# A change to a kernel

A Trainium2 kernel in Tile. Each change is traced through the code before it is run; then its result is given, and at the end why.

## The inputs

From the reference program:

~~~python
D_MODEL = 1024
BATCH = 1
SEQ = 256
DEPTH = 2
HEAD_DIM = 64
MOBA_HEADS = 4
DIFF_HEADS = 4
DSA_HEADS = 4
DIFF_V_DIM = 2 * HEAD_DIM
IDX_HEADS = 8
IDX_DIM = 64
MOBA_BLOCK = 256
MOBA_TOPK = 3
DSA_TOPK_MAX = 256
ROPE_THETA = 10000.0
EPS = 1e-6
Q_BLOCK = 128
MOBA_Q_CHUNK = 32
D_FF = -(-8 * D_MODEL // (3 * 256)) * 256
MOBA_W = MOBA_HEADS * HEAD_DIM
DIFF_QK_W = DIFF_HEADS * 2 * HEAD_DIM
DIFF_V_W = DIFF_HEADS * DIFF_V_DIM
DSA_W = DSA_HEADS * HEAD_DIM
IDX_Q_W = IDX_HEADS * IDX_DIM
MIX_W = MOBA_W + DIFF_V_W + DSA_W
IN_COLS = 3 * MOBA_W + 2 * DIFF_QK_W + DIFF_V_W + 3 * DSA_W + IDX_Q_W + IDX_DIM + IDX_HEADS
kernel_name = "hybrid_moba_diff_dsa_block"
_drawn_inputs = setup_inputs
def setup_inputs(seed: int = 0) -> dict:
    key = jax.random.key(seed)
    ks = jax.random.split(key, 12)
    f32 = jnp.float32
    def nrm(k, shape, scale):
        return jax.random.normal(k, shape, f32) * scale
    return {
        "x": nrm(ks[0], (BATCH, SEQ, D_MODEL), 1.0),
        "attn_norm_g": 1.0 + nrm(ks[1], (DEPTH, D_MODEL), 0.05),
        "w_in": nrm(ks[2], (DEPTH, D_MODEL, IN_COLS), D_MODEL ** -0.5),
        "q_norm_g": 1.0 + nrm(ks[3], (DEPTH, 3, HEAD_DIM), 0.05),
        "k_norm_g": 1.0 + nrm(ks[4], (DEPTH, 3, HEAD_DIM), 0.05),
        "diff_lambda": nrm(ks[5], (DEPTH, 4, HEAD_DIM), 0.1),
        "diff_subln_g": 1.0 + nrm(ks[6], (DEPTH, DIFF_V_DIM), 0.05),
        "w_out": nrm(ks[7], (DEPTH, MIX_W, D_MODEL), MIX_W ** -0.5),
        "ffn_norm_g": 1.0 + nrm(ks[8], (DEPTH, D_MODEL), 0.05),
        "w_gate": nrm(ks[9], (DEPTH, D_MODEL, D_FF), D_MODEL ** -0.5),
        "w_up": nrm(ks[10], (DEPTH, D_MODEL, D_FF), D_MODEL ** -0.5),
        "w_down": nrm(ks[11], (DEPTH, D_FF, D_MODEL), D_FF ** -0.5),
    }
def setup_inputs(seed=0):
    import zlib
    import numpy as np
    out = dict(_drawn_inputs(seed))
    spreads = {}
    factors = {}
    for name, (base, spread) in spreads.items():
        noise = np.random.default_rng([zlib.crc32(name.encode()), seed]).standard_normal(out[name].shape)
        drawn = base * np.exp(spread * noise) if base else spread * noise
        out[name] = __import__('jax').numpy.asarray(drawn.astype(out[name].dtype))
    for name, factor in factors.items():
        out[name] = (out[name] * factor).astype(out[name].dtype)
    return out
~~~

## The kernel

This version passes the check below. Parts that the changes do not touch are left out, as marked.

~~~python
import math
from contextlib import ExitStack
import concourse.bass as bass
import concourse.tile as tile
from concourse import mybir
from concourse.masks import make_identity
from concourse._compat import with_exitstack
F32 = mybir.dt.float32
F32R = mybir.dt.float32r
AF = mybir.ActivationFunctionType
OP = mybir.AluOpType
AX = mybir.AxisListType
P = 128
D = 1024
KT = D // P
S = 256
NT = S // P
HD = 64
DFF = 2816
FC = 256
NFC = DFF // FC
EPS = 1e-6
NEG = -1.0e30
NEG_IDX = -3.0e38
TOPK = S // 4
CHUNKS = {
# ... lines 27 to 35 left out
PIECE = 1024
X_FIRST = {0: [(0, 0), (1, 0)], 1: [(0, 1), (1, 1)]}
OUT_ORDER = [(0, 1), (6, 7), (2, 3), (4, 5)]
LOG=[];NAMES=[]
class Slots:
    def __init__(self, tiles):
        self.free = [(0.0, n, t) for n, t in enumerate(tiles)]
        self.index = {id(t): n for n, t in enumerate(tiles)}
    def put(self, tile_, when):
        self.free.append((when, self.index[id(tile_)], tile_))
class Event:
    def __init__(self, count=1):
        self.count, self.time = count, 0.0
    def done(self, when):
        self.count -= 1
        self.time = max(self.time, when)
class Timeline:
    LATENCY = 200.0
    SPARE = 1500.0
    SAME = {"PE": 0.0, "DMA": 0.0, "ACT": 130.0, "DVE": 120.0, "POOL": 95.0}
    def __init__(self):
        self.clock = {e: 0.0 for e in self.SAME}
        self.threads = []
        self.seq = 0
    def spawn(self, gen, rank, when=0.0):
        self.seq += 1
        th = {"gen": gen, "rank": rank, "seq": self.seq, "t": when, "eng": None, "req": None}
        self._advance(th, None)
    def _advance(self, th, value):
        try:
            th["req"] = th["gen"].send(value)
        except StopIteration:
            if th in self.threads:
                self.threads.remove(th)
            return
        if th not in self.threads:
            self.threads.append(th)
    def _rank(self, th):
        r = th["rank"]
        return (r() if callable(r) else r, th["seq"])
    def run(self):
        while self.threads:
            best = None
            for th in self.threads:
                kind, arg = th["req"]
                if kind == "wait":
                    if arg.count > 0:
                        continue
                    cand = (max(th["t"], arg.time), 0, self._rank(th), None)
                elif kind == "get":
                    if not arg.free:
                        continue
                    cand = (max(th["t"], min(arg.free)[0]), 0, self._rank(th), None)
                else:
                    opts = []
                    for eng, ns, emit in arg:
                        lat = self.SAME[eng] if eng == th["eng"] else self.LATENCY
                        start = max(self.clock[eng], th["t"] + (lat if th["eng"] else 0.0))
                        opts.append((start + ns, start, eng, ns, emit))
                    end, start, eng, ns, emit = min(
                        opts, key=lambda o: o[0] + (self.SPARE if o[2] == "DVE" else 0.0)
                    )
                    cand = (start, 1, self._rank(th), (end, eng, emit))
                if best is None or cand[:3] < best[0][:3]:
                    best = (cand, th)
            assert best is not None, "threads wait on each other"
            (start, is_op, _, act_), th = best
            if is_op:
                end, eng, emit = act_
                LOG.append((eng,self.clock[eng],end-[o for o in th["req"][1] if o[0]==eng][0][1],end,th["gen"].__name__,getattr(th["gen"].gi_yieldfrom,"__name__",""),len(NAMES)))
                emit()
                LOG[-1]+=(len(NAMES),)
                self.clock[eng] = end
                th["t"], th["eng"] = end, eng
                self._advance(th, end)
            else:
                kind, arg = th["req"]
                if kind == "wait":
                    if arg.time > th["t"]:
                        th["eng"] = "any"
                    th["t"] = max(th["t"], arg.time)
                    self._advance(th, None)
                else:
                    got = min(arg.free)
                    arg.free.remove(got)
                    if got[0] > th["t"]:
                        th["eng"] = "any"
                    th["t"] = max(th["t"], got[0])
                    self._advance(th, got[2])
@with_exitstack
def hybrid_block(
# ... lines 127 to 132 left out
    k_norm_g: bass.AP,
    diff_lambda: bass.AP,
    diff_subln_g: bass.AP,
    w_out: bass.AP,
    ffn_norm_g: bass.AP,
    w_gate: bass.AP,
    w_up: bass.AP,
# ... lines 140 to 143 left out
):
    nc = tc.nc
    class Wrap:
        def __init__(self,e): self.e=e
        def __getattr__(self,k):
            f=getattr(self.e,k)
            def g(*a,**kw):
                r=f(*a,**kw); NAMES.append(r.ins.name if hasattr(r,'ins') else getattr(r,'name',None)); return r
            return g if callable(f) else f
    class WN:
        def __getattr__(self,k):
            v=getattr(tc.nc,k)
            return Wrap(v) if k in('tensor','vector','scalar','gpsimd','sync') else v
    nc0=nc
    nc = WN()
    depth = w_in.shape[0]
    x_in = x_in[0]
    out = out[0]
    sb = ctx.enter_context(tc.tile_pool(name="sb", bufs=1))
    ps = ctx.enter_context(tc.tile_pool(name="ps", bufs=1, space=bass.MemoryType.PSUM))
    ctx.enter_context(tc.manual_schedule())
    uid = [0]
    def tile_(shape, dtype=F32, tag="t", own=True):
        uid[0] += 1
        name = f"{tag}_{uid[0]}"
        return sb.tile(shape, dtype, tag=name if own else tag, name=name)
    banks = []
    for n in range(8):
        banks.append(ps.tile([P, 512], F32, tag=f"bank{n}", name=f"bank{n}"))
    def slots(n, shape, tag):
        return Slots([tile_(shape, tag=tag) for _ in range(n)])
    def A(n, emit, sbuf=False, ap=0):
        return ("op", [("ACT", n / 1.2 + (94 if sbuf else 51) + 93 * ap, emit)])
    def V(n, emit, fast=False, ap=0):
        return ("op", [("DVE", n / (1.92 if fast else 0.96) + 66 + 61 * ap, emit)])
    def G(ns, emit):
        return ("op", [("POOL", ns, emit)])
    def T(ns, emit):
        return ("op", [("PE", ns, emit)])
    def copy_op(dst, src, n, sbuf=False, scale=None):
        ap = 0 if scale is None else 1
        def on_act():
            if scale is None:
                nc.scalar.activation(dst, src, AF.Copy)
            else:
                nc.scalar.activation(dst, src, AF.Copy, scale=scale)
        def on_dve():
            if scale is None:
                nc.vector.tensor_copy(dst, src)
            else:
                nc.vector.tensor_scalar_mul(dst, src, scale)
        a = A(n, on_act, sbuf, ap)[1]
        d = V(n, on_dve, sbuf, ap)[1]
        return ("op", a + d)
    tl = Timeline()
    BANK = Slots(banks)
    xt = [tile_([P, D], tag="x") for t in range(NT)]
    x_ready = [[Event(), Event()] for t in range(NT)]
    ident = tile_([P, P], tag="ident")
    make_identity(nc0, ident)
    ngr = 2 * depth * KT + depth
    grows = tile_([ngr, P], tag="grows")
    gcol = tile_([P, ngr], tag="gcol")
    ropes = tile_([P, NT, 2, HD], tag="ropes")
    gqk = tile_([P, 2, depth * 3 * HD], tag="gqk")
    pens = tile_([P, 2, S], tag="pens")
    nhalf = tile_([P, 8], tag="nhalf")
    nc.gpsimd.memset(nhalf, -0.5)
    warm = tile_([P, 1], tag="warm")
    nlam = tile_([P, depth], tag="nlam")
    lsum = tile_([P, 2 * depth], tag="lsum")
    RAW = slots(3, [P, 2048], "raw")
    HL = Slots([tuple(tile_([P, 2048], F32R, tag=f"w{e}") for e in "hl") for _ in range(4)])
    W2 = slots(4, [P, 512], "w2")
    QR = slots(3, [P, 8, HD], "qr")
    SM = slots(2, [P, 3 * P], "sm")
    PP = slots(5, [P, 3 * P], "p")
    ATT = Slots(["a", "b", "c"])
    PT = slots(8, [P, 3 * P], "pT")
    SMALL = slots(24, [P, 8], "small")
    hT = tuple(tile_([P, KT, S], F32R, tag=f"h{e}") for e in "HL")
    mT = tuple(tile_([P, KT, S], F32R, tag=f"m{e}") for e in "HL")
    mH, mL = mT
    rc = tile_([P, NT, 6, HD], tag="rc")
    rs = tile_([P, NT, 6, HD], tag="rs")
    iqT = tile_([P, 4, S], tag="iqT")
    ikT = tile_([P, 1, S], tag="ikT")
    sqT, skT = tile_([P, 2, S], tag="sqT"), tile_([P, 2, S], tag="skT")
    mqT, mkT = sqT, skT
    sv, mv = [[tile_([P, 256], tag="v") for t in range(NT)] for _ in range(2)]
    dv = [tile_([P, 512], tag="dv") for t in range(NT)]
    sco = [tile_([P, S], tag="sco") for t in range(NT)]
    iws = [tile_([P, 8], tag="iw") for t in range(NT)]
    rx = [tile_([P, 1], tag="rx") for t in range(NT)]
    ss2 = [tile_([P, 2], tag="ss2") for t in range(NT)]
    rq = {k: [tile_([P, 8], tag="rq") for t in range(NT)] for k in "dsm"}
    se4 = {k: [tile_([P, 4], tag="se") for t in range(NT)] for k in "sm"}
    def heads(ap):
        return ap.rearrange("p (h d) -> p h d", d=HD)
    def kspan(t):
        return P * (t + 1)
    def toks(t):
        return slice(t * P, (t + 1) * P)
    def causal_pen(t):
        return pens[:, 0, S - kspan(t) :]
    def bcast(ap, n):
        return ap.unsqueeze(2).to_broadcast([P, ap.shape[1], n])
    def quarters(b):
        return b.rearrange("p (k q) -> p k q", q=P)
    def load_cols(src, kts, c0, c1):
        w = c1 - c0
        n = len(kts) * w
        def dma(raw):
            nc.sync.dma_start(
                raw[:, :n].rearrange("p (k c) -> p k c", c=w),
                src[kts[0] * P : (kts[-1] + 1) * P, c0:c1].rearrange("(k p) c -> p k c", p=P),
            )
        return n, w, dma
    def load_gu(l, fc, kts):
        n = len(kts) * 2 * FC
        def dma(raw):
            rv = raw[:, :n].rearrange("p (k s c) -> p k s c", s=2, c=FC)
            for s, w in enumerate((w_gate, w_up)):
                nc.sync.dma_start(
                    rv[:, :, s, :],
                    w[l, kts[0] * P : (kts[-1] + 1) * P, fc * FC : (fc + 1) * FC].rearrange(
                        "(k p) c -> p k c", p=P
                    ),
                )
        return n, 2 * FC, dma
    lo4, hi4 = [0, 1, 2, 3], [4, 5, 6, 7]
    def chunk_units(l, name):
        if l == 0 and name == "idx":
            return [[0, 1], [2, 3], hi4]
        if CHUNKS[name][1] - CHUNKS[name][0] <= 256:
            return [lo4 + hi4]
        return [lo4, hi4]
    plan = []
    for l in range(depth):
        for name in CHUNKS:
            c0, c1 = CHUNKS[name]
            for kts in chunk_units(l, name):
                plan.append(((l, name, kts[0]), load_cols(w_in[l], kts, c0, c1)))
        for kts in OUT_ORDER:
            plan.append(((l, "out", kts[0]), load_cols(w_out[l], kts, 0, D)))
# ... lines 289 to 296 left out
    units = {
        key: {"n": n, "w": w, "dma": dma, "raw": Event(), "ready": Event(),
              "h": [Event() for _ in range(0, n, PIECE)]}
        for key, (n, w, dma) in plan
    }
    ahead = [0]
    def load_thread():
        for n, u in enumerate(units.values()):
            if n in X_FIRST:
                for t, hf in X_FIRST[n]:
                    cs = slice(512 * hf, 512 * hf + 512)
                    e = yield (
                        "op",
                        [("DMA", 750.0, lambda: nc.sync.dma_start(xt[t][:, cs], x_in[toks(t), cs]))],
                    )
                    x_ready[t][hf].done(e + 2000.0)
            raw = yield ("get", RAW)
            u["tile"] = raw
            t = yield ("op", [("DMA", u["n"] * 512 / 350.0, lambda: u["dma"](raw))])
            u["raw"].done(t + 2000.0)
    def pieces(n):
        return [slice(c, min(c + PIECE, n)) for c in range(0, n, PIECE)]
    def high_thread():
        for u in units.values():
            yield ("wait", u["raw"])
            u["hl"] = yield ("get", HL)
            for n, cs in enumerate(pieces(u["n"])):
                t = yield copy_op(u["hl"][0][:, cs], u["tile"][:, cs], cs.stop - cs.start, True)
                u["h"][n].done(t)
    def low_thread():
        for u in units.values():
            for n, cs in enumerate(pieces(u["n"])):
                yield ("wait", u["h"][n])
                (h, lo), raw = u["hl"], u["tile"]
                t = yield V(
                    cs.stop - cs.start,
                    lambda: nc.vector.tensor_sub(lo[:, cs], raw[:, cs], h[:, cs].bitcast(F32)),
                )
            RAW.put(raw, t)
            ahead[0] += 1
            u["ready"].done(t)
    def split_rank():
        return 5 if ahead[0] < 2 else 60
    def weight(*key):
        u = units[key]
        yield ("wait", u["ready"])
        n, w = u["n"], u["w"]
        return [v[:, :n].rearrange("p (k c) -> p k c", c=w) for v in u["hl"]]
    def drop(t, *key):
        ahead[0] -= 1
        HL.put(units[key]["hl"], t)
    def mm3(o, aT, kt, tok, w, k, cols, start, stop):
        aH, aL = aT
        wH, wL = w
        n = cols.stop - cols.start
        def emit():
            nc.tensor.matmul(o, aH[:, kt, tok], wH[:, k, cols], start=start, stop=False)
            nc.tensor.matmul(o, aH[:, kt, tok], wL[:, k, cols], start=False, stop=False)
            nc.tensor.matmul(o, aL[:, kt, tok], wH[:, k, cols], start=False, stop=stop)
        return T(3 * (max(n, 256) / 2.4 + 3), emit)
    def rsqrt_mean(dst, ssum, n, inv):
        yield G(170, lambda: nc.gpsimd.tensor_scalar(dst, ssum, inv, EPS, op0=OP.mult, op1=OP.add))
        return (
            yield G(
                290 + 166 * n, lambda: nc.gpsimd.tensor_tensor(dst, dst, nhalf[:, :n], op=OP.pow)
            )
        )
    def transposes(pairs):
        def emit():
            for o, i in pairs:
                nc.tensor.transpose(o, i, ident)
        return T(109 * len(pairs), emit)
    def norm_thread(t, hf, g0, ready):
        yield ("wait", x_ready[t][hf])
        bank = yield ("get", BANK)
        b = quarters(bank)
        yield transposes(
            [(b[:, j, :], xt[t][:, (4 * hf + j) * P : (4 * hf + j + 1) * P]) for j in range(4)]
        )
        xg = yield ("get", W2)
        xv = quarters(xg)
        g = gcol[:, g0 + 4 * hf : g0 + 4 * hf + 4]
        e = yield V(512, lambda: nc.vector.tensor_mul(xv, b, bcast(g, P)), ap=1)
        BANK.put(bank, e)
        ks = slice(4 * hf, 4 * hf + 4)
        h, lo = hT[0][:, ks, toks(t)], hT[1][:, ks, toks(t)]
        yield copy_op(h, xv, 512, True)
        e = yield V(512, lambda: nc.vector.tensor_sub(lo, xv, h.bitcast(F32)))
        W2.put(xg, e)
        ready.done(e)
    def square_thread(t, hf, both):
        yield ("wait", x_ready[t][hf])
        junk = yield ("get", W2)
        e = yield A(
            512,
            lambda: nc.scalar.activation(
                junk, xt[t][:, 512 * hf : 512 * hf + 512], AF.Square,
                accum_out=ss2[t][:, hf : hf + 1],
            ),
            True, 1,
        )
        W2.put(junk, e)
        both.done(e)
    def rx_thread(t, both, ready):
        yield ("wait", both)
        s = ss2[t]
        yield G(170, lambda: nc.gpsimd.tensor_add(s[:, 0:1], s[:, 0:1], s[:, 1:2]))
        e = yield from rsqrt_mean(rx[t], s[:, 0:1], 1, 1.0 / D)
        ready.done(e)
    def norm(g0):
        h_ready = [[Event(), Event()] for t in range(NT)]
        r_ready = [Event() for t in range(NT)]
        for t in range(NT):
            both = Event(2)
            for hf in range(2):
                tl.spawn(norm_thread(t, hf, g0, h_ready[t][hf]), 0)
                tl.spawn(square_thread(t, hf, both), 1)
            tl.spawn(rx_thread(t, both, r_ready[t]), 1)
        return h_ready, r_ready
    def residual_thread(t, hf, bank, done, ready, last):
        cs = slice(512 * hf, 512 * hf + 512)
        yield ("wait", done)
        e = yield V(512, lambda: nc.vector.tensor_add(xt[t][:, cs], xt[t][:, cs], bank))
        BANK.put(bank, e)
        ready.done(e)
        if last:
            yield ("op", [("DMA", 800.0, lambda: nc.sync.dma_start(out[toks(t), cs], xt[t][:, cs]))])
    def rope_apply(b, nh, t, cv, sv_, dst):
        w2 = yield ("get", W2)
        bb = heads(w2)
        n = nh * HD
        yield V(
            n,
            lambda: nc.vector.scalar_tensor_tensor(
                dst, b, rx[t], cv.unsqueeze(1).to_broadcast([P, nh, HD]), op0=OP.mult, op1=OP.mult
            ),
            ap=1,
        )
        def cross(a, o):
            return lambda: nc.vector.scalar_tensor_tensor(
                bb[:, :nh, a : a + 32], b[:, :, o : o + 32], rx[t],
                sv_[:, a : a + 32].unsqueeze(1).to_broadcast([P, nh, 32]),
                op0=OP.mult, op1=OP.mult,
            )
        yield V(n // 2, cross(0, 32), ap=1)
        read = yield V(n // 2, cross(32, 0), ap=1)
        e = yield V(n, lambda: nc.vector.tensor_add(dst, dst, bb[:, :nh, :]))
        W2.put(w2, e)
        return read
    def head_rstd(b, n, t, dst, done):
        w2 = yield ("get", W2)
        sq = heads(w2)[:, :n, :]
        small = yield ("get", SMALL)
        if tl.clock["ACT"] + 2000.0 < tl.clock["DVE"]:
            for h in range(n):
                e = yield A(
                    HD,
                    lambda: nc.scalar.activation(
                        sq[:, h, :], b[:, h, :], AF.Square, scale=rx[t], accum_out=small[:, h : h + 1]
# ... lines 456 to 459 left out
        else:
            e = yield A(
                n * HD, lambda: nc.scalar.activation(sq, b, AF.Square, scale=rx[t]), ap=1
            )
            done["read"].done(e)
            e = yield V(
                n * HD,
                lambda: nc.vector.tensor_reduce(small[:, :n], sq, axis=AX.X, op=OP.add),
            )
        W2.put(w2, e)
        e = yield from rsqrt_mean(dst, small[:, :n], n, 1.0 / HD)
        SMALL.put(small, e)
        if done["neg"]:
            nq = done["neg"]
            e = yield G(
                170,
                lambda: nc.gpsimd.tensor_scalar_mul(dst[:, :nq], dst[:, :nq], -(HD ** -0.5)),
            )
        done["rstd"].done(e)
    def to_pairs(src, dsts, t, done):
        bank = yield ("get", BANK)
        b = quarters(bank)
        n = src.shape[1] // 2
        yield transposes([(b[:, j, :], src[:, 2 * j : 2 * j + 2, :]) for j in range(n)])
        at = 0
        for dst in dsts:
            m = dst.shape[1]
            e = yield copy_op(dst[:, :, toks(t)], b[:, at : at + m, :], m * P)
            at += m
        BANK.put(bank, e)
        done.done(e)
    def qk_thread(t, bank, full, r_ready, parts, rstd, done, r_done):
# ... lines 492 to 494 left out
        nq = sum(p[1] for p in parts if not p[3])
        ev = {"read": Event(), "rstd": Event(), "neg": nq}
        tl.spawn(head_rstd(b, 8, t, rstd, ev), 10, max(full.time, r_ready.time))
        q = yield ("get", QR)
        for h0, nh, j, _, _ in parts:
# ... lines 500 to 502 left out
        yield ("wait", ev["read"])
        BANK.put(bank, max(read, ev["read"].time))
        for h0, nh, _, key, _ in parts:
            if key:
                yield ("wait", ev["rstd"])
                ks = slice(h0, h0 + nh)
                yield V(
                    nh * HD,
                    lambda: nc.vector.tensor_mul(q[:, ks], q[:, ks], bcast(rstd[:, ks], HD)),
                )
        own = Event()
        yield from to_pairs(q, [p[4] for p in parts], t, own)
        QR.put(q, own.time)
        done.done(own.time)
        yield ("wait", ev["rstd"])
        r_done.done(ev["rstd"].time)
    def idx_thread(t, bank, full, r_ready, done):
        yield ("wait", full)
# ... lines 521 to 529 left out
        read = yield from rope_apply(
            heads(bank[:, 0:448]), 7, t, ropes[:, t, 0], ropes[:, t, 1], q[:, 0:7, :]
        )
        BANK.put(bank, read)
        yield V(64, lambda: nc.vector.tensor_copy(q[:, 7, :], q[:, 6, :]), fast=True)
        own = Event()
        yield from to_pairs(q, [iqT[:, 1:4, :], ikT], t, own)
        QR.put(q, own.time)
        done.done(own.time)
    def sv_iq_thread(t, bank, full, r_ready, done, v_done):
        yield ("wait", full)
        yield ("wait", r_ready)
        q = yield ("get", QR)
        read = yield from rope_apply(
            heads(bank[:, 256:384]), 2, t, ropes[:, t, 0], ropes[:, t, 1], q[:, 0:2, :]
        )
        e = yield copy_op(sv[t], bank[:, 0:256], 256, scale=rx[t])
        BANK.put(bank, max(e, read))
        v_done.done(e)
        own = Event()
        yield from to_pairs(q[:, 0:2, :], [iqT[:, 0:1, :]], t, own)
        QR.put(q, own.time)
        done.done(own.time)
    def v_thread(t, bank, full, r_ready, dst, n, done):
        yield ("wait", full)
        yield ("wait", r_ready)
        e = yield copy_op(dst, bank[:, :n], n, scale=rx[t])
        BANK.put(bank, e)
        done.done(e)
    def indexer(t, ready, scored, done, rank):
# ... lines 560 to 564 left out
        for g in range(4 // per):
            for e in range(2):
                hs = [e + 2 * (g * per + i) for i in range(per)]
                rows = slice(HD * e, HD * e + HD)
                token = yield ("get", ATT)
                bank = yield ("get", BANK)
                def scores():
                    for i, h in enumerate(hs):
                        nc.tensor.matmul(
                            bank[:, i * n : (i + 1) * n], iqT[rows, h // 2, toks(t)],
                            ikT[rows, 0, :n], start=True, stop=True,
                        )
                end = yield T(per * (n * 1.69 + 2), scores)
                scored.done(end)
                rl = yield ("get", W2)
                end = yield A(
                    512, lambda: nc.scalar.activation(rl, bank, AF.Relu, scale=HD ** -0.5)
                )
                BANK.put(bank, end)
                ATT.put(token, end)
                for i, h in enumerate(hs):
                    prev = pens[:, 1, S - n :] if first else sc
                    first = False
                    end = yield V(
                        n,
                        lambda: nc.vector.scalar_tensor_tensor(
# ... lines 591 to 598 left out
        for _ in range(TOPK // 8):
# ... lines 600 to 607 left out
        end = yield V(n, lambda: nc.vector.tensor_add(sc, sc, causal_pen(t)))
        done.done(end)
    def softmax_exp(bank, token, pen_of, nrq, se):
        sm = yield ("get", SM)
# ... lines 612 to 637 left out
    def score_op(qT, kT, pair, e, bank):
        rows = slice(HD * e, HD * e + HD)
        def emit():
            for t in range(NT):
                n = kspan(t)
                nc.tensor.matmul(
                    bank[:, t * P : t * P + n], qT[rows, pair, toks(t)], kT[rows, pair, :n],
                    start=True, stop=True,
                )
        return T(216 + 432, emit)
    def probs_T(p, pT):
        bank = yield ("get", BANK)
        e = yield transposes([(bank[:, n * P : (n + 1) * P], p[:, n * P : (n + 1) * P]) for n in range(3)])
        PP.put(p, e)
        e = yield copy_op(pT, bank[:, : 3 * P], 3 * P)
        BANK.put(bank, e)
        return e
# ... lines 655 to 659 left out
        bank = yield ("get", BANK)
# ... lines 661 to 669 left out
    def pv_ops(o, pT, v, cols, t):
        nc.tensor.matmul(o, pT[:, toks(t)], v[0][:, cols], start=True, stop=t == 0)
        if t == 1:
            nc.tensor.matmul(o, pT[:, 2 * P : 3 * P], v[1][:, cols], start=False, stop=True)
    def plain_out(t, pTs, se, v, kt0, ready, used, done):
        for ev in ready:
            yield ("wait", ev)
        bank = yield ("get", BANK)
        def emit():
            for h in range(4):
                cols = slice(h * HD, (h + 1) * HD)
                pv_ops(bank[:, cols], pTs[h], v, cols, t)
        e = yield T(4 * (t + 1) * 215, emit)
        used.done(e)
        if used.count == 0:
            for pT in pTs.values():
                PT.put(pT, used.time)
        on = yield ("get", QR)
        yield V(4, lambda: nc.vector.reciprocal(se[t], se[t]))
        e = yield V(
            256,
            lambda: nc.vector.tensor_mul(on[:, 0:4], heads(bank[:, :256]), bcast(se[t], HD)),
            ap=1,
        )
# ... lines 694 to 741 left out
    def diff_out(l, t, aTs, ready, used, done):
        for ev in ready:
            yield ("wait", ev)
        bank = yield ("get", BANK)
        b = quarters(bank)
        def emit():
            for h in range(4):
                pv_ops(b[:, h, :], aTs[h], dv, slice(h * P, (h + 1) * P), t)
        e = yield T(4 * (t + 1) * 218, emit)
        used.done(e)
        if used.count == 0:
            for aT in aTs.values():
                PT.put(aT, used.time)
        w2 = yield ("get", W2)
        sq = quarters(w2)
        ro = yield ("get", SMALL)
        for h in range(4):
# ... lines 759 to 764 left out
            )
        W2.put(w2, e)
        yield from rsqrt_mean(ro[:, :4], ro[:, :4], 4, 1.0 / P)
        on = yield ("get", QR)
# ... lines 769 to 774 left out
        e = yield transposes([(b2[:, h, :], onv[:, h, :]) for h in range(4)])
        QR.put(on, e)
        subg = gcol[:, 2 * depth * KT + l : 2 * depth * KT + l + 1]
        h, lo = mH[:, 2:6, toks(t)], mL[:, 2:6, toks(t)]
        yield copy_op(h, b2, 512, scale=subg)
        e = yield V(
            512,
            lambda: nc.vector.scalar_tensor_tensor(
                lo, b2, subg, h.bitcast(F32), op0=OP.mult, op1=OP.subtract
            ),
            ap=1,
        )
        BANK.put(bank2, e)
        done.done(e)
    def glu_thread(t, bank, full, r_ready, f4, done):
        yield ("wait", full)
        yield ("wait", r_ready)
        smt = yield ("get", SM)
        sg = smt[:, 0:FC]
        yield A(
            FC, lambda: nc.scalar.activation(sg, bank[:, 0:FC], AF.Silu, scale=rx[t]), ap=1
        )
        ppt = yield ("get", PP)
        ff = ppt[:, 0:FC]
        e = yield V(
            FC,
            lambda: nc.vector.scalar_tensor_tensor(
                ff, bank[:, FC : 2 * FC], rx[t], sg, op0=OP.mult, op1=OP.mult
            ),
            ap=1,
        )
        SM.put(smt, e)
        BANK.put(bank, e)
        bank2 = yield ("get", BANK)
        b2 = quarters(bank2)
        e = yield transposes([(b2[:, k, :], ff[:, k * P : (k + 1) * P]) for k in range(2)])
        PP.put(ppt, e)
        h, lo = f4[:, 0:2, toks(t)], f4[:, 2:4, toks(t)]
        yield copy_op(h, b2[:, 0:2, :], 256)
        e = yield V(256, lambda: nc.vector.tensor_sub(lo, b2[:, 0:2, :], h.bitcast(F32)))
        BANK.put(bank2, e)
        done.done(e)
    def start_thread(loaded):
        n = depth * KT
        nc.scalar.dma_start(grows[0:n, :], attn_norm_g.rearrange("l (k p) -> (l k) p", p=P))
        nc.scalar.dma_start(grows[n : 2 * n, :], ffn_norm_g.rearrange("l (k p) -> (l k) p", p=P))
        nc.scalar.dma_start(grows[2 * n :, :], diff_subln_g)
        nc.scalar.activation(warm, nhalf[:, 0:1], AF.Exp)
        yield ("wait", x_ready[NT - 1][0])
        nc.scalar.dma_start(ropes, rope.rearrange("(t p) s d -> p t s d", p=P))
        for s, g in enumerate((q_norm_g, k_norm_g)):
            nc.scalar.dma_start(gqk[:, s, :], g.rearrange("l j d -> (l j d)").partition_broadcast(P))
        nc.scalar.dma_start(pens, causal.rearrange("s p k -> p s k"))
        loaded.done(x_ready[NT - 1][0].time + 3000.0)
    def gcol_thread():
        bank = yield ("get", BANK)
        yield T(300, lambda: nc.tensor.transpose(bank[:, :ngr], grows, ident[:ngr, :ngr]))
        e = yield V(ngr, lambda: nc.vector.tensor_copy(gcol, bank[:, :ngr]))
        BANK.put(bank, e)
        for l in range(depth):
            c = 2 * depth * KT + l
            yield V(
                1,
                lambda: nc.vector.tensor_scalar_mul(
                    gcol[:, c : c + 1], gcol[:, c : c + 1], 1.0 - lam_init(l)
                ),
            )
    def lam_init(l):
        return 0.8 - 0.6 * math.exp(-0.3 * l)
    def lambda_thread():
        w2 = yield ("get", W2)
        lamb = w2.rearrange("p (l f d) -> p l f d", l=depth, f=4)
        yield (
            "op",
            [("DMA", 800.0, lambda: nc.scalar.dma_start(
                w2, diff_lambda.rearrange("l f d -> (l f d)").partition_broadcast(P)))],
        )
        junk = yield ("get", W2)
        for l in range(depth):
            for e in range(2):
                end = yield V(
                    HD,
                    lambda: nc.vector.tensor_tensor_reduce(
                        junk[:, :HD], lamb[:, l, 2 * e, :], lamb[:, l, 2 * e + 1, :], scale=1.0,
                        scalar=0.0, op0=OP.mult, op1=OP.add,
                        accum_out=lsum[:, 2 * l + e : 2 * l + e + 1],
                    ),
                )
        W2.put(w2, end)
        W2.put(junk, end)
        yield A(4, lambda: nc.scalar.activation(lsum, lsum, AF.Exp), True)
        for l in range(depth):
            yield V(
                1,
                lambda: nc.vector.scalar_tensor_tensor(
                    nlam[:, l : l + 1], lsum[:, 2 * l + 1 : 2 * l + 2], -lam_init(l),
                    lsum[:, 2 * l : 2 * l + 1], op0=OP.add, op1=OP.subtract,
                ),
            )
    def table_thread(l, loaded, done):
        yield ("wait", loaded)
        gl = gqk[:, :, l * 3 * HD : (l + 1) * 3 * HD].rearrange("p s (j d) -> p s j d", d=HD)
        for t in range(NT):
            for s in range(2):
                js = slice(3 * s, 3 * s + 3)
                cc = ropes[:, t, 0, :].unsqueeze(1).to_broadcast([P, 3, HD])
                yield G(550, lambda: nc.gpsimd.tensor_tensor(rc[:, t, js, :], gl[:, s], cc, op=OP.mult))
                for a, b in ((0, 32), (32, 0)):
                    sn = ropes[:, t, 1, a : a + 32].unsqueeze(1).to_broadcast([P, 3, 32])
                    e = yield G(
                        330,
                        lambda: nc.gpsimd.tensor_tensor(
                            rs[:, t, js, a : a + 32], gl[:, s, :, b : b + 32], sn, op=OP.mult
                        ),
                    )
        done.done(e)
    def get_banks(n):
        got = []
        for _ in range(n):
            bank = yield ("get", BANK)
            got.append(bank)
        return got
    def project(l, name, h_ready, spawn_post, t_outer=False):
        c0, c1 = CHUNKS[name]
        w = c1 - c0
        uk = chunk_units(l, name)
        bk = yield from get_banks(NT)
        full = [Event() for _ in range(NT)]
        steps = [(u, t) for u in uk for t in range(NT)]
        if t_outer:
            steps.sort(key=lambda v: v[1])
        left = {u[0]: NT for u in uk}
        for u, t in steps:
            wt = yield from weight(l, name, u[0])
            for k, kt in enumerate(u):
                if h_ready and kt % 4 == 0:
                    yield ("wait", h_ready[t][kt // 4])
                e = yield mm3(
                    bk[t][:, :w], hT, kt, toks(t), wt, k, slice(0, w), kt == 0, kt == KT - 1
                )
            left[u[0]] -= 1
            if left[u[0]] == 0:
                drop(e, l, name, u[0])
            if kt == KT - 1:
                full[t].done(e)
                spawn_post(t, bk[t], full[t])
    def main(loaded):
        for l in range(depth):
            tables = Event()
            tl.spawn(table_thread(l, loaded, tables), 2)
            h_ready, r_ready = norm(l * KT)
            dq_k = tile_([P, 8, S], tag="dqk_f4", own=False)
            dqT, dkT = dq_k[:, 0:4, :], dq_k[:, 4:8, :]
            ev = {k: Event(n) for k, n in (
                ("iq", 4), ("isc", 0), ("sv", 2), ("d", 4), ("s", 2), ("m", 2),
                ("rd", 2), ("rdk", 2), ("rs", 2), ("rm", 2), ("dv", 2), ("mv", 2),
                ("pen", 2), ("msc", 4), ("pTs", 4), ("pTm", 4), ("aT", 4), ("us", 2), ("um", 2), ("ud", 2),
                ("mix_s", 2), ("mix_d", 2), ("mix_m", 2),
            )}
            ev["isc"] = Event(2 + 4)
            pTs, pTm, aTs = {}, {}, {}
            dkr = [tile_([P, 8], tag=f"dkr{t}", own=False) for t in range(NT)]
            yield from project(
                l, "idx", h_ready,
# ... lines 939 to 952 left out
            yield from project(
                l, "mqk", None,
                lambda t, b, f: tl.spawn(
                    qk_thread(
                        t, b, f, r_ready[t],
                        [(0, 4, 0, False, mqT), (4, 4, 3, True, mkT)], rq["m"][t], ev["m"], ev["rm"],
                    ), 10,
                ),
# ... lines 961 to 978 left out
            yield from project(
                l, "dq", None,
                lambda t, b, f: tl.spawn(
                    qk_thread(
                        t, b, f, r_ready[t], [(0, 8, 1, False, dqT)], rq["d"][t], ev["d"], ev["rd"]
                    ), 10,
                ),
# ... lines 986 to 999 left out
            yield from project(
                l, "sqk", None,
                lambda t, b, f: tl.spawn(
                    qk_thread(
                        t, b, f, r_ready[t],
                        [(0, 4, 2, False, sqT), (4, 4, 5, True, skT)], rq["s"][t], ev["s"], ev["rs"],
                    ), 10,
                ),
# ... lines 1008 to 1025 left out
            for t in range(NT):
                tl.spawn(diff_out(l, t, aTs, [ev["aT"], ev["dv"]], ev["ud"], ev["mix_d"]), 11)
            x_ready[:] = [[Event(), Event()] for t in range(NT)]
            b4 = yield from get_banks(4)
            bk = [b4[0:2], b4[2:4]]
            full = [[Event(), Event()] for t in range(NT)]
            for t in range(NT):
                for hf in range(2):
                    tl.spawn(residual_thread(t, hf, bk[t][hf], full[t][hf], x_ready[t][hf], False), 0)
            h2_ready, r2_ready = norm((depth + l) * KT)
            mixed = {6: "mix_s", 2: "mix_d", 4: "mix_d", 0: "mix_m"}
            for part in ((0, 1), (2, 3)):
# ... lines 1038 to 1054 left out
                for u in part:
                    drop(e, l, "out", OUT_ORDER[u][0])
            f4s = tile_([P, 2, 4, S], F32R, tag="dqk_f4", own=False)
            fev = [[Event() for t in range(NT)] for fc in range(NFC)]
            x_ready[:] = [[Event(), Event()] for t in range(NT)]
            bk = full = None
            def down(fcs, t):
                for fc in fcs:
                    key = (l, "down", fc)
                    wt = yield from weight(*key)
                    yield ("wait", fev[fc][t])
                    f4 = f4s[:, fc % 2]
                    order = [(k, hf) for k in range(2) for hf in range(2)]
                    if fc == NFC - 1:
                        order.sort(key=lambda v: v[1])
                    for k, hf in order:
                        e = yield mm3(
                            bk[t][hf], (f4[:, 0:2], f4[:, 2:4]), k, toks(t), wt, k,
                            slice(512 * hf, 512 * hf + 512),
                            fc == 0 and k == 0, fc == NFC - 1 and k == 1,
                        )
                        if fc == NFC - 1 and k == 1:
                            full[t][hf].done(e)
                    if t == NT - 1:
                        drop(e, *key)
            for fc in range(NFC):
                gb = []
                for t in range(NT):
                    bank = yield ("get", BANK)
                    for u in (0, 4):
                        wt = yield from weight(l, "gu", fc, u)
                        if fc == 0:
                            yield ("wait", h2_ready[t][u // 4])
                        for k in range(4):
                            e = yield mm3(
                                bank, hT, u + k, toks(t), wt, k, slice(0, 512),
                                u + k == 0, u + k == KT - 1,
                            )
                        if t == NT - 1:
                            drop(e, l, "gu", fc, u)
                    gfull = Event()
                    gfull.done(e)
                    tl.spawn(
                        glu_thread(t, bank, gfull, r2_ready[t], f4s[:, fc % 2], fev[fc][t]), 10
                    )
                if fc == 0:
                    continue
                if bk is None:
                    b4 = yield from get_banks(4)
                    bk = [b4[0:2], b4[2:4]]
                    full = [[Event(), Event()] for t in range(NT)]
                if fc < NFC - 1:
                    for t in range(NT):
                        yield from down([fc - 1], t)
                else:
                    for t in range(NT):
                        for hf in range(2):
                            tl.spawn(
                                residual_thread(
                                    t, hf, bk[t][hf], full[t][hf], x_ready[t][hf], l == depth - 1
                                ), 0
                            )
                    for t in range(NT):
                        yield from down([fc - 1, fc], t)
    loaded = Event()
    tl.spawn(start_thread(loaded), 0)
    tl.spawn(gcol_thread(), 0)
    tl.spawn(main(loaded), 50)
    tl.spawn(load_thread(), 1)
    tl.spawn(high_thread(), split_rank)
    tl.spawn(low_thread(), split_rank)
    tl.spawn(lambda_thread(), 55)
    tl.run()
_INS = [
    "x", "attn_norm_g", "w_in", "q_norm_g", "k_norm_g", "diff_lambda", "diff_subln_g",
    "w_out", "ffn_norm_g", "w_gate", "w_up", "w_down",
]
_OUTS = [((1, 256, 1024), "float32")]
def _tables():
    import numpy as np
    inv = (1.0 / np.power(10000.0, np.arange(0, HD, 2, dtype=np.float64) / HD)).astype(np.float32)
    ang = (np.arange(S, dtype=np.float32)[:, None] * inv[None, :]).astype(np.float64)
    c, s = np.cos(ang), np.sin(ang)
    rope = np.stack(
        [np.concatenate([c, c], 1), np.concatenate([-s, s], 1)], axis=1
    ).astype(np.float32)
    blk = np.tril(np.ones((P, P), bool))
    keep = np.concatenate([np.ones((P, P), bool), blk], axis=1)
    causal = np.stack(
        [np.where(keep, 0.0, NEG), np.where(keep, 0.0, NEG_IDX)]
    ).astype(np.float32)
    return {"rope": rope, "causal": causal}
def kernel(**inputs):
    import numpy as _np
    import concourse.bacc as _bacc
    import concourse.tile as _tile
    from concourse import mybir as _mybir
    from concourse.bass_utils import run_bass_kernel_spmd as _run
    nc = _bacc.Bacc("TRN2", target_bir_lowering=False, num_devices=1)
    arrays, args = {}, []
    named = {n: _np.ascontiguousarray(inputs[n]) for n in _INS}
    named.update(_tables())
    for name, a in named.items():
        arrays[f"in_{name}_dram"] = a
        args.append(
            nc.dram_tensor(f"in_{name}_dram", a.shape, _mybir.dt.from_np(a.dtype), kind="ExternalInput").ap()
        )
    for i, (shape, dtype) in enumerate(_OUTS):
        dt = _mybir.dt.from_np(_np.dtype(dtype))
        args.append(nc.dram_tensor(f"out_{i}_dram", shape, dt, kind="ExternalOutput").ap())
    with _tile.TileContext(nc) as tc:
        hybrid_block(tc, *args)
    r = _run(nc, [arrays], core_ids=[0])
    return r.results[0]["out_0_dram"]
~~~

## The check

Each version is built for the chip and then run in the instruction-level simulator with its race detector on. The run must end, and the outputs must be finite and agree with the reference within bounds. A version can fail by a data race, a semaphore race, a deadlock, NaN or inf, wrong values, a read of memory that it has not written, or a refusal by the build. The simulator fills memory that was never written with NaN and refuses most reads of bytes that still belong to an earlier tile. Tile gives a tile its slot at its first write; tiles of one tag take their slots in the order in which the code first writes them, while other ready work may be reordered; a deadlock over slots is found when the kernel is built. The race detector takes semaphore waits and drains, with what follows from them, as order. Queue order serves between TensorE's matmuls and transposes, except in the row-tile case below; on another engine it does not order a compute instruction's write after an earlier compute instruction's read, whatever the distance. It also counts as data races, when nothing orders them, two engines on one PSUM bank and 32-partition quadrant, reads included; two matmuls from different row tiles of one tiling mode into one bank and quadrant; and two Pool instructions in which different Q7 cores both read or both write the same 16 partitions, the cores being counted from each operand's start partition. A wait on an engine's compute instruction covers its earlier compute instructions. Most reads of SBUF or PSUM bytes last written under another tensor's name are refused, padding included.

## Change 1, to the kernel above

~~~diff
--- before.py
+++ after.py
@@ -202,7 +202,9 @@
     ident = tile_([P, P], tag="ident")
     make_identity(nc0, ident)
     ngr = 2 * depth * KT + depth
-    grows = tile_([ngr, P], tag="grows")
+    grows = tile_([depth * KT, P], tag="grows")
+    grows2 = tile_([ngr - depth * KT, P], tag="grows2")
+    lamb = tile_([P, depth, 4, HD], tag="dqk_f4", own=False)
     gcol = tile_([P, ngr], tag="gcol")
     ropes = tile_([P, NT, 2, HD], tag="ropes")
     gqk = tile_([P, 2, depth * 3 * HD], tag="gqk")
@@ -817,38 +819,46 @@
     def start_thread(loaded):
         n = depth * KT
         nc.scalar.dma_start(grows[0:n, :], attn_norm_g.rearrange("l (k p) -> (l k) p", p=P))
-        nc.scalar.dma_start(grows[n : 2 * n, :], ffn_norm_g.rearrange("l (k p) -> (l k) p", p=P))
-        nc.scalar.dma_start(grows[2 * n :, :], diff_subln_g)
         nc.scalar.activation(warm, nhalf[:, 0:1], AF.Exp)
         yield ("wait", x_ready[NT - 1][0])
         nc.scalar.dma_start(ropes, rope.rearrange("(t p) s d -> p t s d", p=P))
         for s, g in enumerate((q_norm_g, k_norm_g)):
             nc.scalar.dma_start(gqk[:, s, :], g.rearrange("l j d -> (l j d)").partition_broadcast(P))
         nc.scalar.dma_start(pens, causal.rearrange("s p k -> p s k"))
-        loaded.done(x_ready[NT - 1][0].time + 3000.0)
-    def gcol_thread():
+        nc.scalar.dma_start(grows2[0:n, :], ffn_norm_g.rearrange("l (k p) -> (l k) p", p=P))
+        nc.scalar.dma_start(grows2[n:, :], diff_subln_g)
+        nc.scalar.dma_start(
+            lamb.rearrange("p l f d -> p (l f d)"),
+            diff_lambda.rearrange("l f d -> (l f d)").partition_broadcast(P),
+        )
+        loaded.done(x_ready[NT - 1][0].time + 6000.0)
+    def warm_up(n):
         bank = yield ("get", BANK)
-        yield T(300, lambda: nc.tensor.transpose(bank[:, :ngr], grows, ident[:ngr, :ngr]))
-        e = yield V(ngr, lambda: nc.vector.tensor_copy(gcol, bank[:, :ngr]))
+        def emit():
+            for _ in range(n):
+                nc.tensor.transpose(bank[:, 0:P], ident, ident)
+        yield T(3000.0, emit)
+        BANK.put(bank, 3000.0)
+    def gcol_thread(rows, c0, start):
+        yield ("wait", start)
+        n = rows.shape[0]
+        bank = yield ("get", BANK)
+        yield T(110, lambda: nc.tensor.transpose(bank[:, :n], rows, ident[:n, :n]))
+        e = yield V(n, lambda: nc.vector.tensor_copy(gcol[:, c0 : c0 + n], bank[:, :n]))
         BANK.put(bank, e)
-        for l in range(depth):
-            c = 2 * depth * KT + l
-            yield V(
-                1,
-                lambda: nc.vector.tensor_scalar_mul(
-                    gcol[:, c : c + 1], gcol[:, c : c + 1], 1.0 - lam_init(l)
-                ),
-            )
+        if c0:
+            for l in range(depth):
+                c = 2 * depth * KT + l
+                yield V(
+                    1,
+                    lambda: nc.vector.tensor_scalar_mul(
+                        gcol[:, c : c + 1], gcol[:, c : c + 1], 1.0 - lam_init(l)
+                    ),
+                )
     def lam_init(l):
         return 0.8 - 0.6 * math.exp(-0.3 * l)
-    def lambda_thread():
-        w2 = yield ("get", W2)
-        lamb = w2.rearrange("p (l f d) -> p l f d", l=depth, f=4)
-        yield (
-            "op",
-            [("DMA", 800.0, lambda: nc.scalar.dma_start(
-                w2, diff_lambda.rearrange("l f d -> (l f d)").partition_broadcast(P)))],
-        )
+    def lambda_thread(start):
+        yield ("wait", start)
         junk = yield ("get", W2)
         for l in range(depth):
             for e in range(2):
@@ -860,7 +870,6 @@
                         accum_out=lsum[:, 2 * l + e : 2 * l + e + 1],
                     ),
                 )
-        W2.put(w2, end)
         W2.put(junk, end)
         yield A(4, lambda: nc.scalar.activation(lsum, lsum, AF.Exp), True)
         for l in range(depth):
@@ -1117,13 +1126,17 @@
                     for t in range(NT):
                         yield from down([fc - 1, fc], t)
     loaded = Event()
+    early = Event()
+    early.done(4600.0)
+    tl.spawn(warm_up(28), 0)
+    tl.spawn(gcol_thread(grows, 0, early), 0)
     tl.spawn(start_thread(loaded), 0)
-    tl.spawn(gcol_thread(), 0)
+    tl.spawn(gcol_thread(grows2, depth * KT, loaded), 9)
     tl.spawn(main(loaded), 50)
     tl.spawn(load_thread(), 1)
     tl.spawn(high_thread(), split_rank)
     tl.spawn(low_thread(), split_rank)
-    tl.spawn(lambda_thread(), 55)
+    tl.spawn(lambda_thread(loaded), 8)
     tl.run()
 _INS = [
     "x", "attn_norm_g", "w_in", "q_norm_g", "k_norm_g", "diff_lambda", "diff_subln_g",
~~~

### Trace

1. The diff, hunk by hunk.
 - Tiles: `grows` shrinks to [16, 128]. `grows2` is new, [18, 128]. `lamb` is new, [128, 2, 4, 64], in the one-slot tag "dqk_f4".
 - `start_thread`: the attention gains load into `grows` as before. The FFN and subln gains go to `grows2`, after `pens`. `diff_lambda` goes to `lamb`. `loaded` is stamped +6000 instead of +3000.
 - `warm_up(28)` is new: 28 transposes of `ident` into one bank, charged 3000 ns on PE.
 - `gcol_thread(rows, c0, start)`: split in two, each call waiting on an event, and writing `gcol[:, c0 : c0 + n]`.
 - `lambda_thread(start)`: waits on an event, drops its own DMA and its W2 slot, and reads `lamb`.
 - The spawns: `early.done(4600.0)`; the first gcol thread waits on `early`, the second and lambda on `loaded`, with ranks 0, 9 and 8.

2. Shapes. depth = 2 and KT = 8, so ngr = 34. `grows` has 16 rows, and `grows[0:n, :]` with n = 16 fills them. `grows2` has 34 - 16 = 18 rows: `grows2[0:n, :]` takes 16 and `grows2[n:, :]` takes 2, matching `diff_subln_g` [2, 128]. The transposes give [128, 16] and [128, 18] into one bank, with `ident[:n, :n]` of matching size. Columns 0..15 and 16..33 cover `gcol` exactly. The scaled columns c = 32 + l belong to the second part and are scaled after its copy. `rows.shape[0]` is an attribute that `to_pairs` already takes from whole tiles (`src.shape[1]`). The shapes close.

3. The tag "dqk_f4". `lamb` needs 2048 bytes per partition, and `dq_k` 8 * 256 * 4 = 8192, so the slot does not grow. Could `dq_k` take the slot before `lamb` is done? `main` calls `tile_` for `dq_k` on its spawn, but a slot is given at first write. `lamb` is written in `start_thread` once x_ready[1][0] is due. `dq_k` is first written by `to_pairs` after the "dq" projection, which follows the idx and mqk weight units. `lambda_thread` has rank 8, ahead of the rank 10 threads, and becomes ready at `loaded`. Its four reads come well before the dq copies. This order holds.

4. Warm-up. `nc.tensor.transpose(bank[:, 0:P], ident, ident)` reads `ident`, which `make_identity` writes earlier in the code. All 28 writes go from one engine into one bank from the same full-size tile, with queue order between them. `BANK.put(bank, 3000.0)` returns the bank; a later user is ordered by the dependence on the same tile. No wait is lost.

5. Who writes `gcol[:, 0:4]` before its first read? The reader is `norm_thread`: `nc.vector.tensor_mul(xv, b, bcast(g, P))` with `g = gcol[:, g0 + 4 * hf : g0 + 4 * hf + 4]`. Its waits are `yield ("wait", x_ready[t][hf])` and the slot gets. Nothing in it waits for gcol. The instruction order is therefore whatever `Timeline.run` emits, which always takes the smallest `(start, is_op, rank)`. In the old code the gcol copy needed no event: PE 0 to 300, DVE start 500, long before any x arrives.

6. The norm threads exist from the start: `tl.spawn(main(loaded), 50)` advances `main` through `norm(l * KT)` to its first `get`. The DMA clock then runs as follows.
 - x piece (0,0): start 0, end 750, x_ready[0][0] = 2750.
 - x piece (1,0): end 1500, x_ready[1][0] = 3500.
 - The first weight unit starts at 1500 or later, so its `raw` event is at 3500 or later. It reads [0, 1], at least 448 columns each (the thread uses `bank[:, 0:448]`), hence n >= 896 and at least 1310 ns. Its `raw` time is 1500 + 1310 + 2000 = 4810 or more.

7. norm_thread(0, 0), traced with the new PE clock.
 - Its wait is met at 2750, and "eng" becomes "any".
 - It gets a bank: at most one is held by warm-up and two by `get_banks(NT)` out of eight.
 - Four transposes: start = max(3000, 2750 + 200) = 3000, end = 3000 + 436 = 3436.
 - It gets a W2 tile: four exist, and `lambda_thread` no longer holds one, so at this time only square_thread(0, 0), and at 3500 the (1, 0) pair, can want others.
 - The DVE multiply: start = max(clock[DVE], 3436 + 200).

8. Is the DVE clock above 3636 through other work? `low_thread` follows a high copy, after 4810. Residual, rope and GLU threads need projections. `lambda_thread` and the second gcol thread wait on `loaded`, which is at least 3500 + 6000 = 9500. The squares run on ACT. `rx_thread` uses POOL. So clock[DVE] is 0, and the multiply is a candidate at 3636.

9. gcol_thread(grows, 0, early). `early.done(4600.0)` sets time to 4600 with count 0. The wait's candidate is `max(th["t"], arg.time)` = 4600. After that, PE starts at 4800 at the earliest, ends at 4910, and the DVE copy into `gcol` starts at 5110. Rank 0 does not help, since the start time is compared before rank. Even the wait, at 4600, is taken later than the multiply at 3636.

10. Could norm_thread be held back by something else? A get with a free entry at 0 is a candidate at the thread's own time. The only event is x_ready[0][0] = 2750. So the first multiply is emitted before any instruction that writes `gcol`. The second one, for (1, 0), waits on 3500, has its transposes at 3700 to 4136, and its multiply at max(3636 + 660, 4336) = 4336, again before 5110. Both read `gcol` columns 0..3.

11. Does the framework reorder this into a correct program? Dependences are recorded from access history, so a read issued before the write becomes the earlier access. The later copy must then wait for the read. Nothing makes the multiply wait for the copy. `gcol` is a tile of its own tag, so no earlier contents exist: its bytes were never written.

12. Remaining places. The FFN columns 16..31 and the subln columns are first read at the second norm and in `diff_out`, after `loaded`; the copy precedes them. `ropes` and `pens` keep their emission point, and `loaded` only moves later in the model. No excess of SBUF arises: `grows2` adds a small row.

13. Weighing. The unwritten read of `gcol` in norm_thread(0, 0) and (1, 0) is certain, because the planner's order is deterministic. It is met at the first vector multiply of the kernel. The other accesses close. The expected first failure is a read of never-written memory; a NaN would be the same fault seen later.

Verdict before the run: it reads memory that it has not written, or goes out of bounds (chance of passing: 4 in 100).

### Result

The version read memory that it had not written, or went out of bounds.

~~~text
RuntimeError: Attempt to read data for sbuf tensor gcol_7_81 (id: 12) accessed memory that's uninitialized
~~~

## Trying a fix

Steps 5 to 10 found it: `gcol_7_81` is `gcol`, read by `norm_thread`'s multiply at 3636, before the copy at 5110 is emitted. The repair ties that read to the copy by an event; one per half also covers the second norm. Moving `early` would only shift times.

~~~diff
--- before.py
+++ after.py
@@ -207,4 +207,5 @@
     lamb = tile_([P, depth, 4, HD], tag="dqk_f4", own=False)
     gcol = tile_([P, ngr], tag="gcol")
+    gdone = [Event(), Event()]
     ropes = tile_([P, NT, 2, HD], tag="ropes")
     gqk = tile_([P, 2, depth * 3 * HD], tag="gqk")
@@ -376,4 +377,5 @@
             [(b[:, j, :], xt[t][:, (4 * hf + j) * P : (4 * hf + j + 1) * P]) for j in range(4)]
         )
+        yield ("wait", gdone[int(g0 >= depth * KT)])
         xg = yield ("get", W2)
         xv = quarters(xg)
@@ -847,4 +849,5 @@
         e = yield V(n, lambda: nc.vector.tensor_copy(gcol[:, c0 : c0 + n], bank[:, :n]))
         BANK.put(bank, e)
+        gdone[int(c0 > 0)].done(e)
         if c0:
             for l in range(depth):
~~~

An unfinished event is skipped by `Timeline.run`, so the multiply can be emitted only after the copy that fills its columns. The new risk is a cycle over slots. A waiting norm thread holds one bank and no W2 tile; with two early norm threads and two projection banks, `gcol_thread` still finds a free one. The later start shifts the planned order, and with it the use of the shared slot of `lamb`, but its reads stay far ahead of `dq_k`. Chance of passing: 88 in 100.

The patched version passed the check.

The pass confirms that the read waits for its copy, and that the banks and `lamb`'s shared slot serve in this plan; the patched version was not run on a chip. The patch cures the fault and keeps the change. It gives up starting the first multiplies before that copy. The wait for the second norm was not tested alone. `diff_out` still reads its scaled gain column with no wait on `gcol_thread` in the printed lines.

## Why change 1 failed

The deciding rule comes from the code: `Timeline.run` emits by smallest modelled start time, so emission order follows the plan unless an unfinished `Event` or an empty set of slots holds a thread. The same unguarded read stands in the original, where the copy was planned at 500, since its thread had no event to wait on.

A chip would be harmed, as the code settles: the multiply precedes the only write of those columns and would use leftover bytes as norm gains.

The trace in hindsight. Steps 7 to 9 decided it and hold when recounted.

Step 3's "well before the dq copies" was an estimate. It rests on model ranks and on a plan partly left out (`qk_thread`, `CHUNKS`). The patched version keeps `lamb` in "dqk_f4", so its pass settles that doubt in the simulator for its own, slightly shifted plan.

Step 12's "the copy precedes them" was also asserted without times. The patched version makes the second norm wait on `gdone[1]`, while `diff_out`, partly left out, gets no such wait in the printed lines.

To carry over. When a change delays the producer of a shared tile, or brings a reader forward, in a kernel whose emission order comes from modelled times, check that every reader waits on an event which that producer completes. Otherwise compare the two planned start times.
